# A change to a kernel

A Trainium2 kernel in Tile for eight cores. Each change is traced through the code before it is run; then its result is given, and at the end why.

## The inputs

From the reference program:

~~~python
D_MODEL = 1024
BATCH = 1
SEQ = 512
DEPTH = 2
CHUNK = 64
N_META = 16
WINDOW = 128
WINDOW_CHUNKS = WINDOW // CHUNK
HEAD_DIM = 64
ATTN_WIDTH = D_MODEL // 2
N_Q_HEADS = ATTN_WIDTH // HEAD_DIM
N_KV_HEADS = max(1, N_Q_HEADS // 4)
GQA_GROUP = N_Q_HEADS // N_KV_HEADS
KV_WIDTH = N_KV_HEADS * HEAD_DIM
ROPE_THETA = 10000.0
POOL_WIDTH = D_MODEL - ATTN_WIDTH
POOL_SIZES = (2, 4, 8, 16)
N_POOL_GROUPS = len(POOL_SIZES)
POOL_GROUP = POOL_WIDTH // N_POOL_GROUPS
IN_WIDTH = ATTN_WIDTH + 2 * KV_WIDTH + POOL_WIDTH
MIX_WIDTH = ATTN_WIDTH + POOL_WIDTH
D_FF = ((8 * D_MODEL // 3 + 127) // 128) * 128
CONV_WIDTH = 3
EPS = 1e-6
NEG_INF = -1e30
kernel_name = "hymba_swa_sink_pool_convffn"
_drawn_inputs = setup_float32
def setup_float32(seed: int = 0) -> dict:
    key = jax.random.key(0)
    ks = jax.random.split(key, 17)
    def nrm(k, shape, scale):
        return scale * jax.random.normal(k, shape, jnp.float32)
    return {
        "x": nrm(ks[0], (BATCH, SEQ, D_MODEL), 1.0),
        "meta_tokens": nrm(ks[1], (N_META, D_MODEL), 1.0),
        "attn_norm_g": 1.0 + nrm(ks[2], (DEPTH, D_MODEL), 0.02),
        "w_in": nrm(ks[3], (DEPTH, D_MODEL, IN_WIDTH), D_MODEL ** -0.5),
        "q_norm_g": 1.0 + nrm(ks[4], (DEPTH, HEAD_DIM), 0.02),
        "k_norm_g": 1.0 + nrm(ks[5], (DEPTH, HEAD_DIM), 0.02),
        "sinks": nrm(ks[6], (DEPTH, N_Q_HEADS), 0.5),
        "w_pool": nrm(ks[7], (DEPTH, N_POOL_GROUPS, POOL_GROUP, POOL_GROUP), POOL_GROUP ** -0.5),
        "pool_scale": 1.0 + nrm(ks[8], (DEPTH, POOL_WIDTH), 0.02),
        "w_out": nrm(ks[9], (DEPTH, MIX_WIDTH, D_MODEL), MIX_WIDTH ** -0.5),
        "ffn_norm_g": 1.0 + nrm(ks[10], (DEPTH, D_MODEL), 0.02),
        "w_gate": nrm(ks[11], (DEPTH, D_MODEL, D_FF), D_MODEL ** -0.5),
        "w_up": nrm(ks[12], (DEPTH, D_MODEL, D_FF), D_MODEL ** -0.5),
        "conv_w": nrm(ks[13], (DEPTH, CONV_WIDTH, D_FF), CONV_WIDTH ** -0.5),
        "conv_b": nrm(ks[14], (DEPTH, D_FF), 0.01),
        "w_down": nrm(ks[15], (DEPTH, D_FF, D_MODEL), D_FF ** -0.5),
    }
def setup_float32(seed=0):
    import zlib
    import numpy as np
    out = dict(_drawn_inputs(seed))
    spreads = {}
    factors = {'attn_norm_g': 3.397,
     'q_norm_g': 8.0,
     'k_norm_g': 8.0,
     'sinks': 8.0,
     'pool_scale': 3.806,
     'ffn_norm_g': 2.938,
     'conv_b': 8.0}
    for name, (base, spread) in spreads.items():
        noise = np.random.default_rng([zlib.crc32(name.encode()), seed]).standard_normal(out[name].shape)
        drawn = base * np.exp(spread * noise) if base else spread * noise
        out[name] = __import__('jax').numpy.asarray(drawn.astype(out[name].dtype))
    for name, factor in factors.items():
        out[name] = (out[name] * factor).astype(out[name].dtype)
    return out
def setup_inputs():
    return {k: jnp.asarray(v).astype(jnp.bfloat16) for k, v in setup_float32(0).items()}
~~~

## The kernel

This version passes the check below. Parts that the changes do not touch are left out, as marked.

~~~python
import numpy as np
import ml_dtypes
from concourse import mybir
import concourse.bass as bass
from concourse.replica_groups import PhysicalAddress, get_dma_mask_from_physical, logical_to_physical_core_id
F32 = mybir.dt.float32
BF = mybir.dt.bfloat16
F16 = mybir.dt.float16
ACT = mybir.ActivationFunctionType
ALU = mybir.AluOpType
AX = mybir.AxisListType
G8 = [list(range(8))]
CORES = ("core_a", "core_b", "hbm")
DEPTH, D, T, OWN, META, HID = 2, 1024, 80, 64, 16, 352
EPS = 1e-6
POOLS = (2, 4, 8, 16)
HT = (128, 128, 96)
def input_shard_spec():
    return {
        "x": (None, CORES, None),
        "w_gate": (None, None, CORES),
        "w_up": (None, None, CORES),
        "w_down": (None, CORES, None),
        "conv_w": (None, None, CORES),
        "conv_b": (None, CORES),
    }
# ... lines 27 to 66 left out
def kernel(tc, ins, outs):
# ... lines 68 to 72 left out
    with contextlib.ExitStack() as es:
        cst = es.enter_context(tc.sbuf_pool(name="cst", bufs=1))
        wts = es.enter_context(tc.sbuf_pool(name="wts", bufs=1))
        wk = es.enter_context(tc.sbuf_pool(name="wk", bufs=2))
        wk1 = es.enter_context(tc.sbuf_pool(name="wk1", bufs=1))
        psp = es.enter_context(tc.psum_pool(name="psp", bufs=1))
        def ps(shape, dt=F32, *, bank):
            n = 1
            for s in shape[1:]:
                n *= s
            full = psp.tile([128, 512], F32, name=f"ps{bank}")
            ap = full[:] if dt == F32 else full[:].bitcast(dt)
            ap = ap[0:shape[0], 0:n]
            if len(shape) == 3:
                ap = ap.rearrange("p (a b) -> p a b", b=shape[2])
            elif len(shape) == 4:
                ap = ap.rearrange("p (a b c) -> p a b c", b=shape[2], c=shape[3])
            return ap
        mm = nc.tensor.matmul
        V, S, P = nc.vector, nc.scalar, nc.gpsimd
        ET = mybir.EngineType
        es.enter_context(tc.manual_schedule(engines={ET.PE, ET.Activation, ET.DVE, ET.SP}))
        SYNC = mybir.DependencyInfo(mybir.DependencyClass.Sync, mybir.DependencyReason.DATA)
        def after(dma, gate):
            tc.add_manual_dep(dma.ins, gate.ins.name, SYNC, reason="load order")
        def bc(ap, shape):
            return ap.to_broadcast(shape)
        xt = cst.tile([T, D], BF, name="xt")
        eyeb = cst.tile([128, 128], BF, name="eyeb")
        stg = cst.tile([4, 128], BF, name="stg")
        sks = cst.tile([2, 8], BF, name="sks")
        sta = cst.tile([16, 128], BF, name="sta")
        stb = cst.tile([48, 128], BF, name="stb")
# ... lines 106 to 108 left out
        S.dma_start(out=eyeb[:], in_=eyeb_t[:, :])
        S.dma_start(out=sta[:], in_=ins["attn_norm_g"].rearrange("l (k p) -> (l k) p", p=128))
        S.dma_start(out=stg[2:4, 0:64], in_=ins["k_norm_g"][:, :])
        S.dma_start(out=stg[0:2, 0:64], in_=ins["q_norm_g"][:, :])
        S.dma_start(out=sks[:, 0:8], in_=ins["sinks"][:, :])
        pidP = nc.gpsimd.partition_id()
        W = []
        for l in range(DEPTH):
            W.append(dict(
                win=wts.tile([128, 8, 768], BF, name=f"win{l}"),
                wq=wts.tile([128, 8, 4, 2, 64], BF, name=f"wq{l}"),
                wout=wts.tile([128, 8, D], BF, name=f"wout{l}"),
                wpool=wts.tile([128, 4, 128], BF, name=f"wpool{l}"),
                wg=wts.tile([128, 8, 384], BF, name=f"wg{l}"),
                wu=wts.tile([128, 8, HID], BF, name=f"wu{l}"),
                wd=wts.tile([128, 3, D], BF, name=f"wd{l}"),
            ))
        rope = cst.tile([128, 2, T], F32, name="rope")
        amat = cst.tile([T, 4, T], BF, name="amat")
        ahal = cst.tile([16, 4, T], BF, name="ahal")
        mrow = cst.tile([1, 145], BF, name="mrow")
        perm = cst.tile([128, 128], F32, name="perm")
        blk = cst.tile([128, 128], BF, name="blk")
        sel = cst.tile([8, 5, 128], BF, name="sel")
        def ld_kv(l, ks):
            src = ins["w_in"][l].rearrange("(k p) c -> p k c", p=128)
            return nc.sync.dma_start(out=W[l]["win"][:, ks, 0:256], in_=src[:, ks, 512:768])
        def ld_u(l, ks):
            src = ins["w_in"][l].rearrange("(k p) c -> p k c", p=128)
            return nc.sync.dma_start(out=W[l]["win"][:, ks, 256:768], in_=src[:, ks, 768:1280])
        QT = []
        def ld_q(l, ks):
            src = ins["w_in"][l].rearrange("(k p) c -> p k c", p=128)
            i = len(QT)
            qt = wk1.tile([128, 4, 512], BF, name=f"qt{i}", tag=("xall0", "xall1", "ys0", "ys1")[i])
            QT.append(qt)
            return nc.sync.dma_start(out=qt[:], in_=src[:, ks, 0:512])
        def cp_q(l, half, eng):
            ks = slice(4 * half, 4 * half + 4)
            for a in range(2):
                dst = W[l]["wq"][:, ks, :, a, :]
                src = QT[2 * l + half][:, :, 256 * a:256 * a + 256].rearrange("p k (s d) -> p k s d", d=64)
                if eng is S or eng is None and a == 1:
                    S.activation(dst, src, ACT.Copy)
                else:
                    V.tensor_copy(dst, src)
        def ld_wpool(l):
            return nc.sync.dma_start(out=W[l]["wpool"][:], in_=ins["w_pool"][l].rearrange("g c d -> c g d"))
        def ld_wout_hi(l, kk=(4, 6)):
            wo = ins["w_out"][l]
            return [nc.sync.dma_start(out=W[l]["wout"][:, k:k + 2, :], in_=wo[128 * k:128 * k + 256, :].rearrange("(k p) c -> p k c", p=128))
                    for k in kk]
        def ld_wout_lo(l, aa=(0, 1)):
            wo = ins["w_out"][l]
            return [nc.sync.dma_start(out=W[l]["wout"][64 * a:64 * a + 64, 0:4, :],
                                      in_=wo[256 * a:256 * a + 256, :].rearrange("(s d) c -> d s c", d=64)) for a in aa]
        def ld_gu(l):
            return [nc.sync.dma_start(out=W[l][n][:, :, 0:HID], in_=ins[s][l].rearrange("(k p) c -> p k c", p=128))
                    for n, s in (("wg", "w_gate"), ("wu", "w_up"))]
        def ld_d(l):
            return [nc.sync.dma_start(out=W[l]["wd"][:, 0:2, :], in_=ins["w_down"][l, 0:256, :].rearrange("(k p) c -> p k c", p=128)),
                    nc.sync.dma_start(out=W[l]["wd"][0:96, 2, :], in_=ins["w_down"][l, 256:352, :])]
# ... lines 171 to 176 left out
        ld_q(0, K1)
        P.dma_start(out=rope[:], in_=rope_t[bass.ds(pidP, 1)].rearrange("o p a t -> (o p) a t"))
        P.dma_start(out=perm[:], in_=perm_t[:, :])
        P.dma_start(out=blk[:], in_=blk_t[:, :])
        P.dma_start(out=mrow[:], in_=mask_t[bass.ds(pidP, 1)].rearrange("o p t -> (o p) t"))
        P.dma_start(out=sel[:], in_=sel_t[:, :, :])
        P.dma_start(out=amat[:], in_=a_t[bass.ds(pidP, 1)].rearrange("o p a t -> (o p) a t"))
        P.dma_start(out=ahal[:], in_=ah_t[bass.ds(pidP, 1)].rearrange("o p a t -> (o p) a t"))
        P.dma_start(out=stb[16:24, :], in_=ins["pool_scale"].rearrange("l (k p) -> (l k) p", p=128))
        P.dma_start(out=stb[0:16, :], in_=ins["ffn_norm_g"].rearrange("l (k p) -> (l k) p", p=128))
# ... lines 187 to 190 left out
        ones = cst.tile([128, 128], BF, name="ones")
        V.memset(ones[:], 1.0)
        onesd = cst.tile([128, 128], BF, name="onesd")
        V.memset(onesd[:], 1.0 / 128)
        pmx = cst.tile([128, T + 1], BF, name="pmx")
        V.memset(pmx[:], 0.0)
        gat = cst.tile([128, 3, 18], BF, name="gat")
        gat2 = cst.tile([128, 530], BF, name="gat2")
        V.memset(gat[:, :, 0:2], 0.0)
        wz = cst.tile([128, 512], BF, name="wz")
        V.memset(wz[:], 0.0)
        pidV = nc.vector.partition_id()
        kall = cst.tile([128, 9, 64], F16, name="kall")
        vall = cst.tile([64, 9, 128], BF, name="vall")
        uall = cst.tile([16, 9, 512], BF, name="uall")
        V.memset(kall[:, 0, :], 0.0)
        V.memset(vall[:, 0, :], 0.0)
        V.memset(uall[:, 0, :], 0.0)
        def spin(n, bank):
            wp = ps([128, 512], bank=bank)
            for i in range(n):
                mm(wp, lhsT=wz[:, 0:128], rhs=wz[:], start=(i == 0), stop=(i == n - 1))
        spin(5, 0)
        h = wk.tile([128, 8, T], F32, name="h")
        xps = []
        for half in range(2):
            xp = ps([128, 4, T], BF, bank=1 + half)
            for k in range(4):
                kk = half * 4 + k
                nc.tensor.transpose(xp[:, k, :], xt[:, kk * 128:kk * 128 + 128], eyeb[0:T, 0:T])
            xps.append(xp)
        sap = ps([128, 16], BF, bank=3)
        nc.tensor.transpose(sap, sta[:], eyeb[0:16, 0:16])
        spin(3, 4)
        vec = cst.tile([128, 16], F32, name="vec")
        vgs = cst.tile([128, 6], F32, name="vgs")
        V.tensor_copy(vec[:], sap)
        V.tensor_copy(stg[:, 64:128], stg[:, 0:64])
        V.tensor_copy(h[:, 0:4, :], xps[0])
        S.activation(h[:, 4:8, :], xps[1], ACT.Copy)
        qg = cst.tile([128, 2], F32, name="qg")
        snt = cst.tile([8, 2], BF, name="snt")
        vecb = cst.tile([128, 48], F32, name="vecb")
        def late_stg0():
            stp = ps([128, 6], BF, bank=6)
            nc.tensor.transpose(stp[:, 0:4], stg[:], eyeb[0:4, 0:4])
            nc.tensor.transpose(stp[0:8, 4:6], sks[:], eyeb[0:2, 0:2])
            return stp
        def late_stg1(stp):
            V.tensor_copy(vgs[:, 0:4], stp[:, 0:4])
            V.tensor_copy(snt[:], stp[0:8, 4:6])
            V.tensor_scalar(qg[:], vgs[:, 0:2], 0.125, None, op0=ALU.mult)
        def late_vecb():
            sbp = ps([128, 48], BF, bank=2)
            nc.tensor.transpose(sbp, stb[:], eyeb[0:48, 0:48])
            V.tensor_copy(vecb[:], sbp)
        def rms_tiles():
            return wk1.tile([128, 8, T], F16, name="hn"), wk1.tile([128, 8, T], BF, name="sq")
        hn, sq = rms_tiles()
        hg = wk1.tile([128, 8, T], F32, name="hg")
        r1 = wk1.tile([128, T], F32, name="r1")
        S.activation(sq[:, 0:4, :], h[:, 0:4, :], ACT.Square)
        S.activation(sq[:, 4:8, :], h[:, 4:8, :], ACT.Square)
        ms1 = ps([128, T], bank=1)
        for k in range(8):
            mm(ms1, lhsT=ones[:], rhs=sq[:, k, :], start=(k == 0), stop=(k == 7))
        stp = late_stg0()
        spin(5, 4)
        for ks in (K0, K1):
            hii = V.tensor_tensor(hg[:, ks, :], h[:, ks, :], bc(vec[:, ks].unsqueeze(2), [128, 4, T]), ALU.mult)
        S.activation(r1[:], ms1, ACT.Ln, bias=EPS, scale=1.0 / D)
        S.activation(r1[:], r1[:], ACT.Exp, scale=-0.5)
        cp_q(0, 0, V)
        for ks in (K0, K1):
            V.tensor_tensor(hn[:, ks, :], hg[:, ks, :], bc(r1[:].unsqueeze(1), [128, 4, T]), ALU.mult)
        cp_q(0, 1, None)
        late_stg1(stp)
        d = ld_u(0, K0)
        after(d, hii)
        ld_u(0, K1)
        def sinks_and_mask(l):
            sc = [ps([128, 2, 145], bank=6), ps([128, 307], bank=7)]
            sm = sc[1][:, 290:307]
            sc[1] = sc[1][:, 0:290].rearrange("p (a b) -> p a b", b=145)
            for a in range(2):
                for pr in range(2):
                    mm(sc[a][:, pr, 80:145], lhsT=ones[0:1, :], rhs=mrow[:, 80:145], start=(pr == 0), stop=False, skip_group_check=True)
                    mm(sc[a][:, pr, 144:145], lhsT=sel[:, 2 * a + pr, :], rhs=snt[:, l:l + 1], start=False, stop=True, skip_group_check=True)
            mm(sm[:, 16:17], lhsT=sel[:, 4, :], rhs=snt[:, l:l + 1], start=False, stop=True, skip_group_check=True)
            return sc, sm
        for l in range(DEPTH):
            w = W[l]
            last = l == DEPTH - 1
            kp = ps([128, T], bank=0)
            qp = [ps([128, 2, T], bank=2 + i) for i in range(2)]
            def kmm(k):
                mm(kp, lhsT=w["win"][:, k, 0:128], rhs=hn[:, k, :], start=(k == 0), stop=(k == 7))
            def qmm(k, ss=range(4)):
                for s in ss:
                    mm(qp[s // 2][:, s % 2, :], lhsT=w["wq"][:, k, s].rearrange("p a d -> p (a d)"), rhs=hn[:, k, :],
                       start=(k == 0 and s % 2 == 0), stop=(k == 7), skip_group_check=True)
            vp = ps([T, 128], bank=4)
            up = ps([T, 512], bank=5)
            def vmm(k):
                mm(vp, lhsT=hn[:, k, :], rhs=w["win"][:, k, 128:256], start=(k == 0), stop=(k == 7))
            def umm(c):
                for k in range(8):
                    mm(up[:, 256 * c:256 * c + 256], lhsT=hn[:, k, :], rhs=w["win"][:, k, 256 + 256 * c:512 + 256 * c],
                       start=(k == 0 and c == 0), stop=(k == 7), skip_group_check=True)
            ks_ = wk1.tile([128, T], F32, name="ks")
            sqk = wk1.tile([128, T], BF, name="sqk")
            fk = wk1.tile([128, T], F32, name="fk")
            rok = ps([128, T + 1], bank=5)
            mst = rok[0:T, T:T + 1]
            rok = rok[:, 0:T]
            msk = ps([128, T], bank=1)
            for k in range(4):
                kmm(k)
            if last:
                for k in range(4):
                    qmm(k)
            for k in range(4, 8):
                kmm(k)
            S.activation(ks_[:], kp, ACT.Copy, scale=vgs[:, 2 + l:3 + l])
            S.activation(sqk[:], kp, ACT.Square)
            if last:
                ms = ps([128, T], bank=6)
                et = wk1.tile([128, T], BF, name="et")
                rt = wk1.tile([T, 1], F32, name="rt")
                for k in range(8):
                    mm(ms, lhsT=ones[:], rhs=sq[:, k, :], start=(k == 0), stop=(k == 7))
                V.scalar_tensor_tensor(et[:], ms, EPS * D, cr[:], op0=ALU.add, op1=ALU.mult)
                for c in range(2):
                    for k in range(4, 8):
                        qmm(k, (2 * c, 2 * c + 1))
            else:
                for k in range(4):
                    qmm(k)
                for k in range(8):
                    vmm(k)
            mm(rok, lhsT=perm[:], rhs=ks_[:], start=True, stop=True)
            mm(msk, lhsT=blk[:], rhs=sqk[:], start=True, stop=not last)
            if last:
                mm(msk, lhsT=onesd[:], rhs=et[:], start=False, stop=True)
            else:
                sc, sm = sinks_and_mask(0)
                for c in range(2):
                    for k in range(4, 8):
                        qmm(k, (2 * c, 2 * c + 1))
            ebias = 0.0 if last else EPS
            if not last:
                S.activation(fk[:], msk, ACT.Ln, bias=ebias)
                S.activation(fk[:], fk[:], ACT.Exp, scale=-0.5)
            t1k = wk1.tile([128, T], F32, name="t1k")
            t2k = wk1.tile([128, T], F32, name="t2k")
            kf = wk1.tile([128, 144], F16, name="kf")
            def kfin():
                V.tensor_tensor(t2k[:], rok, rope[:, 1, :], ALU.mult)
                V.tensor_tensor(t1k[:], t1k[:], t2k[:], ALU.add)
                return V.tensor_tensor(kf[:, 0:80], t1k[:], fk[:], ALU.mult)
            V.tensor_tensor(t1k[:], ks_[:], rope[:, 0, :], ALU.mult)
            if l == 0:
                kfi = kfin()
            qs = wk1.tile([128, 4, T], F32, name="qs")
            sqq = wk1.tile([128, 4, T], BF, name="sqq")
            t1 = wk1.tile([128, 4, T], F32, name="t1")
            t2 = wk1.tile([128, 4, T], F32, name="t2")
            fq = wk1.tile([128, 4, T], F32, name="fq")
            CP = (slice(0, 2), slice(2, 4))
            roq = []
            msq = []
            for c in range(2):
                S.activation(qs[:, CP[c], :], qp[c], ACT.Copy, scale=qg[:, l:l + 1])
                S.activation(sqq[:, CP[c], :], qp[c], ACT.Square)
                V.tensor_tensor(t1[:, CP[c], :], qs[:, CP[c], :], bc(rope[:, 0:1, :], [128, 2, T]), ALU.mult)
                if last and c == 0:
                    V.tensor_tensor(t2k[:], rok, rope[:, 1, :], ALU.mult)
            for c in range(2):
                roq.append(ps([128, 2, T], bank=c))
                mm(roq[c], lhsT=perm[:], rhs=qs[:, CP[c], :], start=True, stop=True)
                V.tensor_tensor(t2[:, CP[c], :], roq[c], bc(rope[:, 1:2, :], [128, 2, T]), ALU.mult)
                if last and c == 0:
                    V.tensor_tensor(t1k[:], t1k[:], t2k[:], ALU.add)
                msq.append(ps([128, 2, T], bank=2 + c))
                mm(msq[c], lhsT=blk[:], rhs=sqq[:, CP[c], :], start=True, stop=not last)
                if last:
                    mm(msq[c], lhsT=onesd[:], rhs=bc(et[:].unsqueeze(1), [128, 2, T]), start=False, stop=True)
            if last:
                S.activation(fk[:], msk, ACT.Ln, bias=ebias)
            S.activation(fq[:, CP[0], :], msq[0], ACT.Ln, bias=ebias)
            if last:
                S.activation(fk[:], fk[:], ACT.Exp, scale=-0.5)
                kfi = V.tensor_tensor(kf[:, 0:80], t1k[:], fk[:], ALU.mult)
            S.activation(fq[:, CP[1], :], msq[1], ACT.Ln, bias=ebias)
            for c in range(2):
                S.activation(fq[:, CP[c], :], fq[:, CP[c], :], ACT.Exp, scale=-0.5)
            if last:
                mm(mst, lhsT=et[0:1, :], rhs=ones[0:1, 0:1], start=True, stop=True)
                S.activation(rt[:], mst, ACT.Ln, scale=1.0 / EPS)
                S.activation(rt[:], rt[:], ACT.Exp, scale=-0.5)
                for k in range(8):
                    vmm(k)
            umm(0)
            if last:
                sc, sm = sinks_and_mask(1)
            us = wk1.tile([T, 512], BF, name="us")
            qf = wk1.tile([128, 4, 64], F16, name="qf")
            qm = wk1.tile([128, 4, META], F16, name="qm")
            vs = wk1.tile([T, 128], BF, name="vs")
            for c in range(2):
                V.tensor_tensor(t1[:, CP[c], :], t1[:, CP[c], :], t2[:, CP[c], :], ALU.add)
            for c in range(2):
                V.tensor_tensor(qf[:, CP[c], :], t1[:, CP[c], 0:64], fq[:, CP[c], 0:64], ALU.mult)
            with tc.collective(replica_groups=G8, shared_outs=[kall[:], vall[:]], sems=2) as cc:
                ik = cc.remote_dma_broadcast_einops(kall[:, 1:9, :], kf[:, 0:64], remote_sem=cc.sems[1], repeat="R p f -> S p R f")
                cc.wait_inc(cc.sems[1], ik, acquire=[kall[:]])
                V.tensor_copy(kf[:, 80:144], kall[:, bass.ds(pidV, 1), :].squeeze(1))
                V.tensor_tensor(qm[:], t1[:, :, 64:80], fq[:, :, 64:80], ALU.mult)
                if last:
                    V.tensor_scalar(vs[:], vp, rt[:], None, op0=ALU.mult)
                else:
                    V.tensor_copy(vs[:], vp)
                iv = cc.remote_dma_broadcast_einops(vall[:, 1:9, :], vs[0:64, :], remote_sem=cc.sems[0], repeat="R p f -> S p R f")
                cc.wait_inc(cc.sems[0], iv, acquire=[vall[:]])
            vpr = wk1.tile([64, 128], BF, name="vpr")
            upr = uall[:, bass.ds(pidT, 1), :].squeeze(1)
            if l == 0:
                late_vecb()
            S.activation(us[:, 0:256], up[:, 0:256], ACT.Copy, scale=rt[:] if last else 1.0)
            negm = wk1.tile([128, 5], F32, name="negm")
            for a in range(2):
                A = slice(64 * a, 64 * a + 64)
                for pr in range(2):
                    mm(sc[a][:, pr, 0:144], lhsT=qf[A, 2 * pr:2 * pr + 2, :].rearrange("p s t -> p (s t)"), rhs=kf[A, :],
                       start=False, stop=True, skip_group_check=True)
            for a in range(2):
                A = slice(64 * a, 64 * a + 64)
                mm(sm[A, 0:16], lhsT=qm[A].rearrange("p s t -> p (s t)"), rhs=kf[A, 64:80], start=False, stop=True, skip_group_check=True)
            umm(1)
            pj = wk1.tile([128, 4, 145], BF, name="pj")
            den = wk1.tile([128, 5], F32, name="den")
            for a in range(2):
                V.tensor_reduce(negm[:, 2 * a:2 * a + 2], sc[a], AX.X, ALU.max, negate=True)
            V.tensor_reduce(negm[:, 4:5], sm, AX.X, ALU.max, negate=True)
            for j in range(4):
                S.activation(pj[:, j, :], sc[j // 2][:, j % 2, :], ACT.Exp, bias=negm[:, j:j + 1], accum_out=den[:, j:j + 1])
            S.activation(pmx[:, 64:81], sm, ACT.Exp, bias=negm[:, 4:5], accum_out=den[:, 4:5])
            usi = S.activation(us[:, 256:512], up[:, 256:512], ACT.Copy, scale=rt[:] if last else 1.0)
            with tc.collective(replica_groups=G8, shared_outs=[uall[:]], sems=1) as cc:
                iu = cc.remote_dma_broadcast_einops(uall[:, 1:9, :], us[48:64, :], remote_sem=cc.sems[0], repeat="R p f -> S p R f")
                cc.wait_inc(cc.sems[0], iu, acquire=[uall[:]])
            if l == 0:
                d = ld_wpool(0)
                after(d, kfi)
                ld_wout_lo(0)
                d = ld_wout_hi(0)
                after(d[0], usi)
                ld_gu(0)
            else:
                d = ld_gu(1)
                after(d[0], usi)
                ld_d(1)
            pp = ps([128, 4, T], bank=5)
            pds = wk1.tile([128, 4, T], BF, name="pds")
            mix = wk1.tile([128, 8, T], BF, name="mix")
            pt = [None, None]
            pt2 = [None, None]
            pts = wk1.tile([T, 5, 128], BF, name="pts")
            pts2 = wk1.tile([64, 4, 128], BF, name="pts2")
            pmn = wk1.tile([128, T], BF, name="pmn")
            OP = ((0, 4), (4, 6), (6, 8))
            def outp(hf, ks):
                a, b = OP[hf]
                for k in ks:
                    for m in range(a, b):
                        mm(ops[hf][:, m - a, :], lhsT=w["wout"][:, k, 128 * m:128 * m + 128], rhs=mix[:, k, :],
                           start=(k == 0 and m == a), stop=(k == 7), skip_group_check=True)
            def pv(a):
                A = slice(64 * a, 64 * a + 64)
                mm(opa[a][A, :, 0:64], lhsT=vs[:, A], rhs=pts[:, 2 * a:2 * a + 2, :], start=True, stop=False)
                mm(opa[a][A, :, 0:64], lhsT=vpr[:, A], rhs=pts2[:, 2 * a:2 * a + 2, :], start=False, stop=True)
            def nrm(j):
                a, i = j // 2, j % 2
                V.tensor_scalar(pj[:, j, 0:144], pj[:, j, 0:144], rcp[:, j:j + 1], None, op0=ALU.mult)
                if i == 0:
                    pt[a] = ps([T, 2 + a, 128], BF, bank=(1, 4)[a])
                    pt2[a] = ps([64, 2, 128], BF, bank=(2, 0)[a])
                nc.tensor.transpose(pt[a][:, i, :], pj[:, j, 0:80], eyeb[:])
                nc.tensor.transpose(pt2[a][:, i, :], pj[:, j, 80:144], eyeb[:])
            def pcopy(a):
                if a == 0:
                    S.activation(pts[:, 0:2, :], pt[a], ACT.Copy)
                else:
                    V.tensor_copy(pts[:, 2:5, :], pt[a])
                S.activation(pts2[:, 2 * a:2 * a + 2, :], pt2[a], ACT.Copy)
            rcp = wk1.tile([128, 5], F32, name="rcp")
            def rec(j):
                V.reciprocal(rcp[:, j:j + 1], den[:, j:j + 1])
            rec(0)
            nrm(0)
            rec(1)
            nrm(1)
            rec(2)
            nrm(2)
            rec(3)
            rec(4)
            nrm(3)
            V.tensor_scalar(pmn[:], pmx[:, 0:T], rcp[:, 4:5], None, op0=ALU.mult)
            nc.tensor.transpose(pt[1][:, 2, :], pmn[:], eyeb[:])
            pcopy(0)
            V.tensor_copy(vpr[:], vall[:, bass.ds(pidV, 1), :].squeeze(1))
            pcopy(1)
            opa = [ps([128, 4, T], bank=6), ps([128, 4, T], bank=7)]
            ops = [ps([128, n, T], bank=q) for n, q in ((4, 1), (2, 2), (2, 4))]
            for g in range(4):
                mm(pp[:, g, :], lhsT=us[:, 128 * g:128 * g + 128], rhs=amat[:, g, :], start=(g == 0), stop=False, skip_group_check=True)
            pv(0)
            pv(1)
            for c in range(2):
                A = slice(64 * c, 64 * c + 64)
                mm(opa[c][A, :, 64:80], lhsT=vs[:, A], rhs=pts[:, 4, A], start=True, stop=True)
            V.tensor_copy(mix[0:64, 0:4, :], opa[0][0:64])
            S.activation(mix[64:128, 0:4, :], opa[1][64:128], ACT.Copy)
            for g in range(4):
                mm(pp[:, g, :], lhsT=upr[:, 128 * g:128 * g + 128], rhs=ahal[:, g, :], start=False, stop=True, skip_group_check=True)
            S.activation(pds[:], pp, ACT.Copy)
            outp(0, (0, 1, 2, 3))
            yp = ps([128, 4, T], bank=3)
# ... lines 519 to 523 left out
            h2 = wk1.tile([128, 8, T], F32, name="h2")
            for hf in range(3):
                outp(hf, (4, 5, 6, 7))
            sq2 = wk1.tile([128, 8, T], BF, name="sq2", tag="sq")
            hg2 = wk1.tile([128, 8, T], F32, name="hg2", tag="hg")
            ms2 = ps([128, T], bank=3)
            for hf, (a, b) in enumerate(OP):
                ks = slice(a, b)
                V.tensor_tensor(h2[:, ks, :], h[:, ks, :], ops[hf], ALU.add)
                S.activation(sq2[:, ks, :], h2[:, ks, :], ACT.Square)
                for k in range(a, b):
# ... lines 535 to 539 left out
            h = h2
            spin(6, 5)
            r2 = wk1.tile([128, T], F32, name="r2")
            S.activation(r2[:], ms2, ACT.Ln, bias=EPS, scale=1.0 / D)
            S.activation(r2[:], r2[:], ACT.Exp, scale=-0.5)
            S.preload_act_table_set("gelu_and_others")
            xh = [wk1.tile([128, 4, 64], BF, name=f"xh{i}") for i in range(2)]
            xm = wk1.tile([128, 8, META], BF, name="xm")
            xall = [wk1.tile([128, 8, 256], BF, name=f"xall{i}") for i in range(2)]
# ... lines 549 to 556 left out
            if not last:
                gr = wk1.tile([128, 8, T], F32, name="gr")
                cr = wk1.tile([128, T], F32, name="cr")
                V.tensor_tensor(gr[:], bc(r2[:].unsqueeze(1), [128, 8, T]), bc(vec[:, 8:16].unsqueeze(2), [128, 8, T]), ALU.mult)
                V.scalar_tensor_tensor(cr[:], r2[:], EPS / D, r2[:], op0=ALU.mult, op1=ALU.mult)
                d = ld_d(0)
                after(d[0], xmi)
                ld_q(1, K0)
                ld_q(1, K1)
# ... lines 566 to 568 left out
                ld_u(1, K1)
                ld_wpool(1)
            else:
                oall = [wts.tile([64, 8, 128 * n], BF, name=f"oall{i}", tag=("win0", "wg0", "wu0", "wout0")[i]) for i, n in enumerate((2, 2, 2, 2))]
                for o in oall:
                    P.memset(o[:].rearrange("p r f -> p (r f)").bitcast(F32), 0.0)
            PC = ((0, 4), (4, 6), (6, 8)) if last else ((0, 4), (4, 7), (7, 8))
            gps = [ps([128, 512], bank=i) for i in range(6)]
            def gmm(j, i):
                wt = w["wg"] if j < 3 else w["wu"]
                cs = slice(128 * (j % 3), 128 * (j % 3) + (64 if j == 5 else 128))
                xv = xall[i][:].rearrange("p r (k t) -> p k r t", k=4)
                for k in range(4):
                    first, end = i == 0 and k == 0, i == 1 and k == 3
                    if j == 5:
                        for c in range(2):
                            mm(gps[5][64 * c:64 * c + 64, 0:256], lhsT=wt[:, 4 * i + k, cs], rhs=xv[:, k, 4 * c:4 * c + 4], start=first, stop=end)
                    else:
                        mm(gps[j], lhsT=wt[:, 4 * i + k, cs], rhs=xv[:, k], start=first, stop=end)
            cw = lambda j, i: vecb[0:HT[j], 24 + 6 * j + 3 * l + i:25 + 6 * j + 3 * l + i]
            cb = lambda j: vecb[0:HT[j], 42 + 2 * j + l:43 + 2 * j + l]
            mps = ps([128, 6, META], bank=6)
            for j in range(3 if last else 6):
                wt = w["wg"] if j < 3 else w["wu"]
                n = HT[j % 3]
                cs = slice(128 * (j % 3), 128 * (j % 3) + n)
                for k in range(8):
                    mm(mps[0:n, j, :], lhsT=wt[:, k, cs], rhs=xm[:, k, :], start=(k == 0), stop=(k == 7))
            S.activation(gat[:, 0:2, 2:18], mps[:, 0:2, :], ACT.Copy)
            S.activation(gat[0:96, 2, 2:18], mps[0:96, 2, :], ACT.Copy)
            S.activation(gat2[0:96, 16:18], mps[0:96, 2, 14:16], ACT.Copy)
            S.activation(w["wg"][:, :, 352:384], w["wu"][:, :, 320:352], ACT.Copy)
            b2 = wk1.tile([128, 2, 2], F32, name="b2")
# ... lines 602 to 604 left out
            dg = wk1.tile([128, 3, 128], BF, name="dg")
# ... lines 606 to 609 left out
            hid = wk1.tile([128, 3, 528], BF, name="hid")
            if not last:
                cm = wk1.tile([128, 3, META], F32, name="cm")
                gm = wk1.tile([128, 3, META], F32, name="gm")
# ... lines 614 to 624 left out
            for j in range(6):
                gmm(j, 0)
                if j == 3 and not last:
                    ym = wk1.tile([128, 8, META], BF, name="ym")
                    ymr = wk1.tile([128, 8, 128], BF, name="ymr")
# ... lines 630 to 641 left out
            c1 = [wk1.tile([128, 512], F32, name=f"c1{j}") for j in range(2)]
            cps = ps([128, 512], bank=6)
            def evac(j):
                if j < 2:
                    S.activation(c1[j][:], gps[j], ACT.Copy, scale=cw(j, 2))
                else:
                    return S.activation(gat2[0:96, 18:530], gps[2][0:96, :], ACT.Copy)
            def gelu(j):
                n = HT[j]
                ge[j] = wk.tile([128, 512], BF, name="ge")
                src = c1[j][0:n, :] if j < 2 else cps[0:n, :]
                S.activation(ge[j][0:n, :], src, ACT.Gelu, bias=cb(j))
            def pconv(j):
                n = HT[j]
                for i in range(3):
                    mm(cps[0:n, :], lhsT=dg[0:n, i, 0:n], rhs=gat2[0:n, 16 + i:528 + i], start=(i == 0), stop=(i == 2))
            def vconv(j):
                V.scalar_tensor_tensor(c1[j][:, 1:512], gps[j][:, 0:511], cw(j, 1), c1[j][:, 1:512], op0=ALU.mult, op1=ALU.add)
                V.scalar_tensor_tensor(c1[j][:, 2:512], gps[j][:, 0:510], cw(j, 0), c1[j][:, 2:512], op0=ALU.mult, op1=ALU.add)
                V.tensor_tensor(c1[j][:, 0:2], c1[j][:, 0:2], b2[:, j, :], ALU.add)
            def hmul(j, part=0):
                if j < 2:
                    V.tensor_tensor(hid[:, j, 16:528], ge[j][:], gps[3 + j], ALU.mult)
                elif part == 0:
                    V.tensor_tensor(hid[64:96, 2, 16:528], ge[2][64:96, :], gps[2][96:128, :], ALU.mult)
                else:
                    for c in range(2):
                        V.tensor_tensor(hid[0:64, 2, 16 + 256 * c:272 + 256 * c], ge[2][0:64, 256 * c:256 * c + 256],
                                        gps[5][64 * c:64 * c + 64, 0:256], ALU.mult)
            evac(0)
            evac(1)
            g2i = evac(2)
            if not last:
                d = ld_wout_lo(1)
                after(d[0], g2i)
                ld_wout_hi(1, (4,))
            vconv(0)
            gmm(3, 1)
# ... lines 680 to 691 left out
            if not last:
                h3 = wk.tile([128, 8, T], F32, name="h")
                ysm = wk1.tile([128, 128], F32, name="ysm")
            ys = [wk1.tile([128, 8, b - a, 64], BF, name=f"ys{i}" if i == 0 else f"ys{i}_{l}", tag=f"ys{i}") for i, (a, b) in enumerate(PC)]
            yr = [wk1.tile([128, 8, 64 * (b - a)], BF, name=f"yr{i}_{l}", tag=f"yr{i}") for i, (a, b) in enumerate(PC)]
            yps = {}
            def dmm(m, js):
                if m not in yps:
                    yps[m] = ps([128, 512], bank=(0, 1, 7, 2, 3, 4, 5)[m])
                for j in js:
                    n = HT[j]
                    mm(yps[m], lhsT=w["wd"][0:n, j, 128 * m:128 * m + 128], rhs=hid[0:n, j, 16:528], start=(j == 0), stop=(j == 2))
            def yev(m):
                i = [q for q, (a, b) in enumerate(PC) if a <= m < b][0]
                dst = ys[i][:, :, m - PC[i][0], :]
                src = yps[m].rearrange("p (s t) -> p s t", t=64)
                if m == 7:
                    S.activation(dst[:, 0:4], src[:, 0:4], ACT.Copy)
                    V.tensor_copy(dst[:, 4:8], src[:, 4:8])
                elif m % 2 == 0:
                    S.activation(dst, src, ACT.Copy)
                else:
                    V.tensor_copy(dst, src)
            for m in range(4):
# ... lines 716 to 724 left out
            for c in range(2):
# ... lines 726 to 730 left out
                if c == 0:
                    S.activation(dst, y7.rearrange("p (s t) -> p s t", t=64), ACT.Copy)
                else:
                    V.tensor_copy(dst, y7.rearrange("p (s t) -> p s t", t=64))
            so = [y[:] for y in yr]
            with tc.collective(replica_groups=G8, shared_outs=so, sems=len(so)) as cc:
                inc = []
                def rs_send(i):
                    inc.append(cc.remote_dma_broadcast_einops(yr[i][:], ys[i][:].rearrange("p s m t -> p s (m t)"), remote_sem=cc.sems[i],
                                                              rearrange="R p S f -> S p R f"))
                def rs_wait(i):
                    cc.wait_inc(cc.sems[i], inc[i], acquire=[yr[i][:]])
# ... lines 743 to 748 left out
            if not last:
                hn, sq = rms_tiles()
                def hsum(i):
                    a, b = PC[i]
                    sump = ps([128, b - a, 64], bank=(5, 4, 1)[i])
                    for r in range(8):
                        mm(sump, lhsT=eyeb[:], rhs=yr[i][:, r, :].rearrange("p (m t) -> p m t", t=64), start=(r == 0), stop=(r == 7))
                    V.tensor_tensor(h3[:, a:b, 0:64], h[:, a:b, 0:64], sump, ALU.add)
                def hnorm(i):
                    ks = slice(*PC[i])
                    S.activation(sq[:, ks, :], h3[:, ks, :], ACT.Square)
                    return V.tensor_tensor(hn[:, ks, :], h3[:, ks, :], gr[:, ks, :], ALU.mult)
                V.tensor_reduce(ysm[:], ymr[:].rearrange("p r f -> p f r"), AX.X, ALU.add)
                V.tensor_tensor(h3[:, :, 64:80], h[:, :, 64:80], ysm[:].rearrange("p (m t) -> p m t", t=META), ALU.add)
                hsum(0)
                h0i = hnorm(0)
                d = ld_wout_hi(1, (6,))
                after(d[0], h0i)
                hsum(1)
                hsum(2)
                hnorm(1)
                hnorm(2)
                h = h3
            else:
                FQ = ((0, 2), (2, 4), (4, 6), (6, 8))
                fin = []
                fm = []
                def fsum(q):
                    a, b = FQ[q]
                    i = (0, 0, 1, 2)[q]
                    c = 64 * (a - PC[i][0])
                    sump = ps([128, 2, 64], bank=1 + q)
                    for r in range(8):
                        mm(sump, lhsT=eyeb[:], rhs=yr[i][:, r, c:c + 128].rearrange("p (m t) -> p m t", t=64), start=(r == 0), stop=(r == 7))
                    fm.append(wk1.tile([128, 2, 64], BF, name=f"fm{q}", tag=("qf", "vpr", "vs", "qm")[q]))
                    V.tensor_tensor(fm[q][:], h[:, a:b, 0:64], sump, ALU.add)
                def ftr(q):
                    ft = ps([64, 2, 128], BF, bank=(5, 6, 7, 5)[q])
                    for m in range(2):
                        nc.tensor.transpose(ft[:, m, :], fm[q][:, m, :], eyeb[:])
                    fin.append(wk1.tile([64, 256], BF, name=f"fin{q}", tag=("us", "pds", "mix", "qs")[q]))
                    S.activation(fin[q][:].rearrange("p (a b) -> p a b", b=128), ft, ACT.Copy)
                fsum(0)
                fsum(1)
# ... lines 793 to 815 left out
~~~

## The check

Each version is built for the chip and then run in the instruction-level simulator with its race detector on. The run must end, and the outputs must be finite and agree with the reference within bounds. A version can fail by a data race, a semaphore race, a deadlock, NaN or inf, wrong values, a read of memory that it has not written, or a refusal by the build. The simulator fills memory that was never written with NaN and refuses most reads of bytes that still belong to an earlier tile. Tile gives a tile its slot at its first write; tiles of one tag take their slots in the order in which the code first writes them, while other ready work may be reordered; a deadlock over slots is found when the kernel is built. The race detector takes semaphore waits and drains, with what follows from them, as order. Queue order serves between TensorE's matmuls and transposes, except in the row-tile case below; on another engine it does not order a compute instruction's write after an earlier compute instruction's read, whatever the distance. It also counts as data races, when nothing orders them, two engines on one PSUM bank and 32-partition quadrant, reads included; two matmuls from different row tiles of one tiling mode into one bank and quadrant; and two Pool instructions in which different Q7 cores both read or both write the same 16 partitions, the cores being counted from each operand's start partition. A wait on an engine's compute instruction covers its earlier compute instructions. Most reads of SBUF or PSUM bytes last written under another tensor's name are refused, padding included.

## Change 1, to the kernel above

~~~diff
--- before.py
+++ after.py
@@ -197,6 +197,10 @@
         gat = cst.tile([128, 3, 18], BF, name="gat")
         gat2 = cst.tile([128, 530], BF, name="gat2")
         V.memset(gat[:, :, 0:2], 0.0)
+        vpr = cst.tile([T, 128], BF, name="vpr")
+        pts2 = cst.tile([T, 4, 128], BF, name="pts2")
+        V.memset(vpr[:], 0.0)
+        V.memset(pts2[:], 0.0)
         wz = cst.tile([128, 512], BF, name="wz")
         V.memset(wz[:], 0.0)
         pidV = nc.vector.partition_id()
@@ -255,7 +259,7 @@
         for k in range(8):
             mm(ms1, lhsT=ones[:], rhs=sq[:, k, :], start=(k == 0), stop=(k == 7))
         stp = late_stg0()
-        spin(5, 4)
+        spin(3, 4)
         for ks in (K0, K1):
             hii = V.tensor_tensor(hg[:, ks, :], h[:, ks, :], bc(vec[:, ks].unsqueeze(2), [128, 4, T]), ALU.mult)
         S.activation(r1[:], ms1, ACT.Ln, bias=EPS, scale=1.0 / D)
@@ -263,11 +267,11 @@
         cp_q(0, 0, V)
         for ks in (K0, K1):
             V.tensor_tensor(hn[:, ks, :], hg[:, ks, :], bc(r1[:].unsqueeze(1), [128, 4, T]), ALU.mult)
-        cp_q(0, 1, None)
         late_stg1(stp)
         d = ld_u(0, K0)
         after(d, hii)
         ld_u(0, K1)
+        ld_wpool(0)
         def sinks_and_mask(l):
             sc = [ps([128, 2, 145], bank=6), ps([128, 307], bank=7)]
             sm = sc[1][:, 290:307]
@@ -289,8 +293,8 @@
                 for s in ss:
                     mm(qp[s // 2][:, s % 2, :], lhsT=w["wq"][:, k, s].rearrange("p a d -> p (a d)"), rhs=hn[:, k, :],
                        start=(k == 0 and s % 2 == 0), stop=(k == 7), skip_group_check=True)
-            vp = ps([T, 128], bank=4)
             up = ps([T, 512], bank=5)
+            vp = ps([T, 128], bank=4) if not last else None
             def vmm(k):
                 mm(vp, lhsT=hn[:, k, :], rhs=w["win"][:, k, 128:256], start=(k == 0), stop=(k == 7))
             def umm(c):
@@ -314,7 +318,7 @@
             S.activation(ks_[:], kp, ACT.Copy, scale=vgs[:, 2 + l:3 + l])
             S.activation(sqk[:], kp, ACT.Square)
             if last:
-                ms = ps([128, T], bank=6)
+                ms = ps([128, T], bank=4)
                 et = wk1.tile([128, T], BF, name="et")
                 rt = wk1.tile([T, 1], F32, name="rt")
                 for k in range(8):
@@ -333,6 +337,7 @@
             if last:
                 mm(msk, lhsT=onesd[:], rhs=et[:], start=False, stop=True)
             else:
+                cp_q(0, 1, V)
                 sc, sm = sinks_and_mask(0)
                 for c in range(2):
                     for k in range(4, 8):
@@ -357,6 +362,7 @@
             t2 = wk1.tile([128, 4, T], F32, name="t2")
             fq = wk1.tile([128, 4, T], F32, name="fq")
             CP = (slice(0, 2), slice(2, 4))
+            rq = ps([128, 4, T], bank=0)
             roq = []
             msq = []
             for c in range(2):
@@ -366,21 +372,19 @@
                 if last and c == 0:
                     V.tensor_tensor(t2k[:], rok, rope[:, 1, :], ALU.mult)
             for c in range(2):
-                roq.append(ps([128, 2, T], bank=c))
+                roq.append(rq[:, CP[c], :])
                 mm(roq[c], lhsT=perm[:], rhs=qs[:, CP[c], :], start=True, stop=True)
                 V.tensor_tensor(t2[:, CP[c], :], roq[c], bc(rope[:, 1:2, :], [128, 2, T]), ALU.mult)
-                if last and c == 0:
-                    V.tensor_tensor(t1k[:], t1k[:], t2k[:], ALU.add)
                 msq.append(ps([128, 2, T], bank=2 + c))
                 mm(msq[c], lhsT=blk[:], rhs=sqq[:, CP[c], :], start=True, stop=not last)
                 if last:
                     mm(msq[c], lhsT=onesd[:], rhs=bc(et[:].unsqueeze(1), [128, 2, T]), start=False, stop=True)
-            if last:
-                S.activation(fk[:], msk, ACT.Ln, bias=ebias)
+                    if c == 0:
+                        V.tensor_tensor(t1k[:], t1k[:], t2k[:], ALU.add)
+                        S.activation(fk[:], msk, ACT.Ln, bias=ebias)
+                        S.activation(fk[:], fk[:], ACT.Exp, scale=-0.5)
+                        kfi = V.tensor_tensor(kf[:, 0:80], t1k[:], fk[:], ALU.mult)
             S.activation(fq[:, CP[0], :], msq[0], ACT.Ln, bias=ebias)
-            if last:
-                S.activation(fk[:], fk[:], ACT.Exp, scale=-0.5)
-                kfi = V.tensor_tensor(kf[:, 0:80], t1k[:], fk[:], ALU.mult)
             S.activation(fq[:, CP[1], :], msq[1], ACT.Ln, bias=ebias)
             for c in range(2):
                 S.activation(fq[:, CP[c], :], fq[:, CP[c], :], ACT.Exp, scale=-0.5)
@@ -388,11 +392,10 @@
                 mm(mst, lhsT=et[0:1, :], rhs=ones[0:1, 0:1], start=True, stop=True)
                 S.activation(rt[:], mst, ACT.Ln, scale=1.0 / EPS)
                 S.activation(rt[:], rt[:], ACT.Exp, scale=-0.5)
+                vp = ps([T, 128], bank=4)
                 for k in range(8):
                     vmm(k)
             umm(0)
-            if last:
-                sc, sm = sinks_and_mask(1)
             us = wk1.tile([T, 512], BF, name="us")
             qf = wk1.tile([128, 4, 64], F16, name="qf")
             qm = wk1.tile([128, 4, META], F16, name="qm")
@@ -409,10 +412,9 @@
                 if last:
                     V.tensor_scalar(vs[:], vp, rt[:], None, op0=ALU.mult)
                 else:
-                    V.tensor_copy(vs[:], vp)
+                    vsi = V.tensor_copy(vs[:], vp)
                 iv = cc.remote_dma_broadcast_einops(vall[:, 1:9, :], vs[0:64, :], remote_sem=cc.sems[0], repeat="R p f -> S p R f")
                 cc.wait_inc(cc.sems[0], iv, acquire=[vall[:]])
-            vpr = wk1.tile([64, 128], BF, name="vpr")
             upr = uall[:, bass.ds(pidT, 1), :].squeeze(1)
             if l == 0:
                 late_vecb()
@@ -433,17 +435,20 @@
                 V.tensor_reduce(negm[:, 2 * a:2 * a + 2], sc[a], AX.X, ALU.max, negate=True)
             V.tensor_reduce(negm[:, 4:5], sm, AX.X, ALU.max, negate=True)
             for j in range(4):
+                if j == 3:
+                    S.activation(pmx[:, 64:81], sm, ACT.Exp, bias=negm[:, 4:5], accum_out=den[:, 4:5])
                 S.activation(pj[:, j, :], sc[j // 2][:, j % 2, :], ACT.Exp, bias=negm[:, j:j + 1], accum_out=den[:, j:j + 1])
-            S.activation(pmx[:, 64:81], sm, ACT.Exp, bias=negm[:, 4:5], accum_out=den[:, 4:5])
+            spin(2, 3)
             usi = S.activation(us[:, 256:512], up[:, 256:512], ACT.Copy, scale=rt[:] if last else 1.0)
             with tc.collective(replica_groups=G8, shared_outs=[uall[:]], sems=1) as cc:
                 iu = cc.remote_dma_broadcast_einops(uall[:, 1:9, :], us[48:64, :], remote_sem=cc.sems[0], repeat="R p f -> S p R f")
                 cc.wait_inc(cc.sems[0], iu, acquire=[uall[:]])
             if l == 0:
-                d = ld_wpool(0)
-                after(d, kfi)
-                ld_wout_lo(0)
-                d = ld_wout_hi(0)
+                d = ld_wout_lo(0)
+                after(d[0], kfi)
+                d = ld_wout_hi(0, (4,))
+                after(d[0], vsi)
+                d = ld_wout_hi(0, (6,))
                 after(d[0], usi)
                 ld_gu(0)
             else:
@@ -456,7 +461,6 @@
             pt = [None, None]
             pt2 = [None, None]
             pts = wk1.tile([T, 5, 128], BF, name="pts")
-            pts2 = wk1.tile([64, 4, 128], BF, name="pts2")
             pmn = wk1.tile([128, T], BF, name="pmn")
             OP = ((0, 4), (4, 6), (6, 8))
             def outp(hf, ks):
@@ -482,7 +486,7 @@
                     S.activation(pts[:, 0:2, :], pt[a], ACT.Copy)
                 else:
                     V.tensor_copy(pts[:, 2:5, :], pt[a])
-                S.activation(pts2[:, 2 * a:2 * a + 2, :], pt2[a], ACT.Copy)
+                S.activation(pts2[0:64, 2 * a:2 * a + 2, :], pt2[a], ACT.Copy)
             rcp = wk1.tile([128, 5], F32, name="rcp")
             def rec(j):
                 V.reciprocal(rcp[:, j:j + 1], den[:, j:j + 1])
@@ -491,14 +495,15 @@
             rec(1)
             nrm(1)
             rec(2)
+            spin(1, 3)
             nrm(2)
-            rec(3)
             rec(4)
-            nrm(3)
             V.tensor_scalar(pmn[:], pmx[:, 0:T], rcp[:, 4:5], None, op0=ALU.mult)
             nc.tensor.transpose(pt[1][:, 2, :], pmn[:], eyeb[:])
+            rec(3)
+            nrm(3)
             pcopy(0)
-            V.tensor_copy(vpr[:], vall[:, bass.ds(pidV, 1), :].squeeze(1))
+            V.tensor_copy(vpr[0:64, :], vall[:, bass.ds(pidV, 1), :].squeeze(1))
             pcopy(1)
             opa = [ps([128, 4, T], bank=6), ps([128, 4, T], bank=7)]
             ops = [ps([128, n, T], bank=q) for n, q in ((4, 1), (2, 2), (2, 4))]
@@ -760,6 +765,7 @@
                     return V.tensor_tensor(hn[:, ks, :], h3[:, ks, :], gr[:, ks, :], ALU.mult)
                 V.tensor_reduce(ysm[:], ymr[:].rearrange("p r f -> p f r"), AX.X, ALU.add)
                 V.tensor_tensor(h3[:, :, 64:80], h[:, :, 64:80], ysm[:].rearrange("p (m t) -> p m t", t=META), ALU.add)
+                sc, sm = sinks_and_mask(1)
                 hsum(0)
                 h0i = hnorm(0)
                 d = ld_wout_hi(1, (6,))
@@ -780,7 +786,7 @@
                     sump = ps([128, 2, 64], bank=1 + q)
                     for r in range(8):
                         mm(sump, lhsT=eyeb[:], rhs=yr[i][:, r, c:c + 128].rearrange("p (m t) -> p m t", t=64), start=(r == 0), stop=(r == 7))
-                    fm.append(wk1.tile([128, 2, 64], BF, name=f"fm{q}", tag=("qf", "vpr", "vs", "qm")[q]))
+                    fm.append(wk1.tile([128, 2, 64], BF, name=f"fm{q}", tag=("qf", "vs", "qm", "fm3")[q]))
                     V.tensor_tensor(fm[q][:], h[:, a:b, 0:64], sump, ALU.add)
                 def ftr(q):
                     ft = ps([64, 2, 128], BF, bank=(5, 6, 7, 5)[q])
~~~

### Trace

1. The hunks, in order.
 - `vpr` and `pts2` become `cst` tiles with T=80 partitions, zeroed on Vector.
 - `spin(5, 4)` becomes `spin(3, 4)`.
 - `cp_q(0, 1, None)` leaves the prologue and returns as `cp_q(0, 1, V)` inside layer 0. `ld_wpool(0)` moves up.
 - `vp` (bank 4) is created late in the last layer, and `ms` moves from bank 6 to bank 4.
 - `rq`, one [128,4,80] tile in bank 0, replaces `roq` in banks 0 and 1.
 - The last layer's `fk` and `kfi` work moves into the c loop, where the `t1k` add already stood.
 - `sinks_and_mask(1)` moves to the end of layer 0, before `hsum(0)`.
 - `vsi` is named, and the wout loads get gates on `kfi`, `vsi` and `usi`.
 - The `pmx` exp moves before j=3; `spin(2, 3)` and `spin(1, 3)` are added.
 - `rec(4)` and the `pmn` transpose go before `rec(3)` and `nrm(3)`.
 - `pcopy` and the `vpr` copy write rows 0:64.
 - The `fm` tags become qf, vs, qm, fm3.

2. Are rows 64:80 of `vpr` and `pts2` defined? `V.memset(vpr[:], 0.0)` and `V.memset(pts2[:], 0.0)` write all 80 rows under the same names, starting at partition 0. Later writers touch `pts2[0:64, 2 * a:2 * a + 2, :]` and `vpr[0:64, :]`. In `pv`, `lhsT=vpr[:, A]` is 80x64 and `rhs=pts2[:, 2a:2a+2, :]` is 80x2x128, so N=256, which matches an output of 4x64. The extra rows contribute 0 times 0. In layer 1 the same rows 0:64 are overwritten after layer 0's matmuls read them; these are ordinary tile accesses, so the write-after-read gets a semaphore. Values are unchanged.

3. Space: per partition, `vpr` is 256 bytes and `pts2` 1024 bytes, both moved from `wk1` to `cst`. Only tag fm3 is new, at 256 bytes. The growth is small.

4. `cp_q(0, 1, V)`: the test `eng is S or eng is None and a == 1` is false, so both copies run on Vector, with k slice 4:8 of `wq` and source QT[1]. The first reader of that half is the layer 0 `qmm` for k in 4..7, coded after it. Could this form a cycle? Vector's earlier work is `late_stg1(stp)`, whose transposes TensorE issued in the prologue. TensorE then waits on Vector for k=4, and Vector waits for nothing later on TensorE. `vgs`, read by `ks_`, is still written before. Closed.

5. Bank 4. Layer 0: spin, then `vp`, read by `vsi`, then `pt[1]`. The end of layer 0 puts `hsum(1)` in bank 4, read by Vector into `h3`. Layer 1: `ms` is written by eight matmuls and read by Vector into `et`; `vp` is then made and filled by `vmm(0..7)`, and read by `V.tensor_scalar(vs[:], vp, rt[:]...)`. Its first write comes after `et`, since `mst` uses `et`. With one slot per bank, each first write waits for the earlier tile's readers. `vmm` is a closure that looks up `vp` at the call, and the last layer calls it only after the new assignment. No trip meets None.

6. Bank 0: `rq` has 320 fp32 columns, within 512. Its predecessor `kp` is read by ScalarE into `ks_` and `sqk` before `qs`. For c=0, TensorE writes columns 0:160 and Vector reads them into `t2`. For c=1, `mm(roq[1], start=True)` writes columns 160:320 of the same bank. Can that write collide with Vector's read? Both are slices of one tile, and any same-bank pair of two engines within a tensor is serialized, so the second matmul waits for the read. On the flag, the Trainium skill's PSUM page says `first_mm` clears bits over the bank, not data, and nothing accumulates into either half. Values hold.

7. Does that added wait close a loop in the last layer? Vector's order is: t1 for c=0, `t2k`, t1 for c=1, t2 for c=0, the `t1k` add, `kfi`, t2 for c=1. `kfi` needs `fk` from ScalarE, which comes after both `qs`/`sqq` pairs and needs `msk`, finished earlier on TensorE. TensorE's `roq[1]` needs only t2 for c=0, ahead of `kfi`. Both `fk` activations are issued before the Ln of `msq[0]`. No cycle. `t2k` still reads `rok` before `mst` writes that bank. `kfi` is set before the k broadcast reads `kf[:, 0:64]`.

8. `sinks_and_mask(1)`, the riskiest move: banks 6 and 7 must stay untouched until layer 1's score matmuls. Printed uses after it: `hsum` takes banks 5, 4, 1. Layer 1 uses `kp` 0, `qp` 2 and 3, `rok` and `up` 5, `msk` 1, `ms` now 4, `rq` 0, `msq` 2 and 3, `vp` 4. `late_stg0` is prologue only. The next users of 6 and 7 are `opa`, after the exps. Had `ms` stayed in 6, its slot order would conflict; the diff moves it. So the bits set by `start=(pr == 0)` survive for the `start=False` score matmuls, and the sink in column 144 remains.

9. Its inputs `mrow`, `sel` and `snt[:, 1:2]` were written in the prologue. Earlier tiles in 6 and 7 (`mps`, `cps`, `yps[2]`) are evacuated before the reduce-scatter, so their readers do not depend on `hsum`. The writes around `y7` are partly left out, but they precede the send. `sc, sm` made at l=0 are plain variables still bound at l=1, and layer 0's reads of its own `sc` ended long before the rebinding.

10. Row tiles: the K=1 and K=8 products precede the K=64 scores in banks 6 and 7, as coded before; now they lie farther apart. `pv` moves from K=64 to K=80, the row size of `vs`, so both products of a group sit on the same rows.

11. Bank 3 spins: `spin(2, 3)` first writes after `msq[1]` has been read by the Ln of `fq`; `spin(1, 3)` follows, and `yp` comes later. `wz` was zeroed, and the spin tiles have no reader. Harmless.

12. Softmax order: `negm[:, 4:5]` is reduced before the j loop, so the `pmx` exp before j=3 has its bias, and `den[:, 4:5]` precedes `rec(4)`. `nrm(2)` creates `pt[1]` with three blocks; the `pmn` transpose fills block 2 and `nrm(3)` block 1, all before `pcopy(1)` reads 2:5. Transposes overwrite their own columns, so the order does not matter.

13. Loads: `ld_wpool(0)` needs no earlier tile. `d[0]` exists for each list; the k ranges (4,) and (6,) cover 4:8. `vsi` is bound at l=0, the only layer that uses it. Gates on `kfi`, `vsi`, `usi` follow their code order, and none of those three needs wout. The queue cannot block itself.

14. `fm` tags: qf, vs and qm hold 512, 256 and 128 bytes, and a tag takes its largest tile, so 256 fits. The old holders' readers (score matmuls, `pv` and the matmuls after it that read `vs`, the v broadcast) end before `fsum`. The left-out tail that reads `fm` indexes by q; it is not guessed at.

15. Weighing: no printed access lacks an order or a writer. The riskiest is the early write of banks 6 and 7, closed by `ms = ps([128, T], bank=4)`; next is the shared `rq` bank, closed by within-tile bank serialization. The forecast is that the version passes.

Verdict before the run: it passes the check (chance of passing: 86 in 100).

### Result

The version passed the check.

## Why change 1 passed

A near version read memory that it had not written, or went out of bounds:

~~~text
concourse.bass_interp.WorkerFailure: Worker process crashed during simulation: 1 (exit code 1), 2 (exit code 1), 3 (exit code 1), 4 (exit code 1), 5 (exit code 1), 6 (exit code 1), 7 (exit code 1), 8 (exit code 1)
Worker 1 raised RuntimeError: Attempt to read data for sbuf tensor wq0_128 (id: 13) accessed memory that's uninitialized
(The other workers' errors are in this exception's `raised`, and on stderr.)
~~~

From that version to this one:

~~~diff
--- before.py
+++ after.py
@@ -338,4 +338,5 @@
                 mm(msk, lhsT=onesd[:], rhs=et[:], start=False, stop=True)
             else:
+                cp_q(0, 1, V)
                 sc, sm = sinks_and_mask(0)
                 for c in range(2):
@@ -353,6 +354,4 @@
                 V.tensor_tensor(t1k[:], t1k[:], t2k[:], ALU.add)
                 return V.tensor_tensor(kf[:, 0:80], t1k[:], fk[:], ALU.mult)
-            if l == 0:
-                cp_q(0, 1, V)
             V.tensor_tensor(t1k[:], ks_[:], rope[:, 0, :], ALU.mult)
             if l == 0:
~~~

The most easily broken place is the deferred copy of the second half of `wq`. The change drops `cp_q(0, 1, None)` from the prologue, so k slices 4 to 7 of layer 0's `wq` have a writer only at the new `cp_q(0, 1, V)`. That line stands in the `else` branch before `sinks_and_mask(0)` and before the loop that calls `qmm(k, (2 * c, 2 * c + 1))` for k from 4 to 7. Dependencies are tracked from the accesses in the order the code issues them, so each of these matmuls waits for the Vector copies. The earlier `for k in range(4): qmm(k)` reads only the half written by `cp_q(0, 0, V)`.

The near version issued the same call under `if l == 0:` after that branch, hence after the matmuls. No write preceded their read and no wait could arise. The message names `wq0_128` as read while uninitialized; the reader is likely the first `qmm` with k=4, which the message does not name. The rule comes from the check's text and the message; the position comes from the code.

The other moves hold too: `ms` goes to bank 4, so no printed tile takes bank 6 or 7 between `sinks_and_mask(1)` and layer 1's scores, and both `rq` halves are slices of one tile.

The trace in hindsight. The forecast was right. Step 4 decided it: it names QT[1], k slice 4:8, and a first reader "coded after it", the order the near version broke. Step 7 is false in "needs only t2 for c=0": `roq[1]` also reads `qs[:, CP[1], :]`, written by ScalarE; still no cycle, since that write waits on nothing later. Step 12 is false in "`pcopy(1)` reads 2:5": 2:5 is the destination slice of `pts`, while the source is `pt[1]`, blocks 0 to 2. Step 14 is false in placing the reader of `fm` in the left-out tail: the printed `ftr` transposes `fm[q]`, and only its calls are not printed. Step 10's "farther apart" holds for layer 1 alone, since `sinks_and_mask(0)` keeps its distance to layer 0's scores, and only the second product of `pv` changes from K=64 to K=80. Steps 9 and 14 leaned partly on left-out lines. The pass settles for the check the doubts over banks 0, 4, 6 and 7, and over the row tiles of step 10; a chip was not run.

To carry over. When a copy that fills part of a weight tile is deferred past the prologue, find the first instruction in code order that reads that exact slice and check that the copy is issued before it.
